# A change to a kernel

A Trainium2 kernel in Tile for eight cores. Each change is traced through the code before it is run; then its result is given, and at the end why.

## The inputs

From the reference program:

~~~python
D_MODEL = 1024
BATCH = 1
SEQ = 256
DEPTH = 1
DEC_BATCH = 1
DEC_SEQ = 2048
PAST_LEN = 512
GRID_W = 64
N_HEADS = 4
HEAD_DIM = 64
V_DIM = 2 * HEAD_DIM
ATTN_WIDTH = N_HEADS * V_DIM
QK_WIDTH = N_HEADS * 2 * HEAD_DIM
N_FOUR_GROUPS = 4
FOUR_GROUP = 128
FOUR_WIDTH = N_FOUR_GROUPS * FOUR_GROUP
PROJ_WIDTH = 2 * QK_WIDTH + ATTN_WIDTH + FOUR_WIDTH
MIX_WIDTH = ATTN_WIDTH + FOUR_WIDTH
D_FF = 4 * D_MODEL
ROPE_BASE = 10000.0
ROPE_AXIS_DIM = HEAD_DIM // 2
Q_BLOCK = 128
EPS = 1e-6
kernel_name = "hybrid_diffattn_fnet_prefix_dit_step"
_drawn_inputs = setup_float32
def setup_float32(seed: int = 0) -> dict:
    key = jax.random.key(0)
    ks = jax.random.split(key, 24)
    f32 = jnp.float32
    nrm = lambda k, shape, s: (jax.random.normal(k, shape, f32) * s)
    return {
        'x_prompt': nrm(ks[0], (BATCH, SEQ, D_MODEL), 1.0),
        'x_sample': nrm(ks[1], (DEC_BATCH, DEC_SEQ, D_MODEL), 1.0),
        'c': nrm(ks[2], (DEC_BATCH, D_MODEL), 1.0),
        'cache_k': nrm(ks[3], (DEC_BATCH, DEPTH, PAST_LEN, N_HEADS, 2, HEAD_DIM), 1.0),
        'cache_v': nrm(ks[4], (DEC_BATCH, DEPTH, PAST_LEN, N_HEADS, V_DIM), 1.0),
        'c_ctx': nrm(ks[5], (D_MODEL,), 1.0),
        'w_mod': nrm(ks[6], (DEPTH, D_MODEL, 6 * D_MODEL), 0.5 * D_MODEL ** -0.5),
        'b_mod': nrm(ks[7], (DEPTH, 6 * D_MODEL), 0.02),
        'norm1_g': 1.0 + nrm(ks[8], (DEPTH, D_MODEL), 0.02),
        'w_in': nrm(ks[9], (DEPTH, D_MODEL, PROJ_WIDTH), D_MODEL ** -0.5),
        'q_norm_g': 1.0 + nrm(ks[10], (DEPTH, HEAD_DIM), 0.02),
        'k_norm_g': 1.0 + nrm(ks[11], (DEPTH, HEAD_DIM), 0.02),
        'lambda_q1': nrm(ks[12], (DEPTH, HEAD_DIM), 0.1),
        'lambda_k1': nrm(ks[13], (DEPTH, HEAD_DIM), 0.1),
        'lambda_q2': nrm(ks[14], (DEPTH, HEAD_DIM), 0.1),
        'lambda_k2': nrm(ks[15], (DEPTH, HEAD_DIM), 0.1),
        'subln_g': 1.0 + nrm(ks[16], (DEPTH, V_DIM), 0.02),
        'w_four': nrm(ks[17], (DEPTH, N_FOUR_GROUPS, FOUR_GROUP, FOUR_GROUP), FOUR_GROUP ** -0.5),
        'w_out': nrm(ks[18], (DEPTH, MIX_WIDTH, D_MODEL), MIX_WIDTH ** -0.5),
        'norm2_g': 1.0 + nrm(ks[19], (DEPTH, D_MODEL), 0.02),
        'w1': nrm(ks[20], (DEPTH, D_MODEL, D_FF), D_MODEL ** -0.5),
        'w2': nrm(ks[21], (DEPTH, D_FF, D_MODEL), D_FF ** -0.5),
    }
def setup_float32(seed=0):
    import zlib
    import numpy as np
    out = dict(_drawn_inputs(seed))
    spreads = {}
    factors = {'cache_k': 4.783,
     'cache_v': 4.024,
     'norm1_g': 3.117,
     'q_norm_g': 8.0,
     'k_norm_g': 2.759,
     'lambda_q1': 8.0,
     'lambda_k1': 3.667,
     'lambda_q2': 64.0,
     'lambda_k2': 8.0,
     'subln_g': 23.943,
     'norm2_g': 6.17}
    for name, (base, spread) in spreads.items():
        noise = np.random.default_rng([zlib.crc32(name.encode()), seed]).standard_normal(out[name].shape)
        drawn = base * np.exp(spread * noise) if base else spread * noise
        out[name] = __import__('jax').numpy.asarray(drawn.astype(out[name].dtype))
    for name, factor in factors.items():
        out[name] = (out[name] * factor).astype(out[name].dtype)
    return out
def setup_inputs():
    return {k: jnp.asarray(v).astype(jnp.bfloat16) for k, v in setup_float32(0).items()}
~~~

## The kernel

This version passes the check below. Parts that the changes do not touch are left out, as marked.

~~~python
import math
import numpy as np
import ml_dtypes
from concourse import mybir
import concourse.bass as bass
from concourse.masks import make_identity
BF = mybir.dt.bfloat16
F32 = mybir.dt.float32
HF = mybir.dt.float16
ACTF = mybir.ActivationFunctionType
OP = mybir.AluOpType
AX = mybir.AxisListType
G8 = [list(range(8))]
EPS = 1e-6
LAM_INIT = 0.8 - 0.6 * math.exp(-0.3 * 0)
def input_shard_spec():
    hd = ("core_a", "core_b")
    al = ("core_a", "core_b", "hbm")
    return {
        "x_sample": (None, al, None),
        "cache_k": (None, None, None, hd, None, None),
        "cache_v": (None, None, None, hd, None),
        "w_four": (None, hd, None, None),
    }
def _tables():
# ... lines 26 to 42 left out
    N = 2048
# ... lines 44 to 68 left out
def kernel(tc, ins, outs):
# ... lines 70 to 82 left out
    with contextlib.ExitStack() as st:
        P = st.enter_context(tc.sbuf_pool(name="cst", bufs=1))
        W = st.enter_context(tc.sbuf_pool(name="wk", bufs=2))
        PS = st.enter_context(tc.psum_pool(name="ps", bufs=2))
        PA = st.enter_context(tc.psum_pool(name="pa", bufs=1))
# ... lines 88 to 91 left out
        KB = 1024
        W4 = {"pT": (0, 3), "ac": (6144, 2), "oo": (10304, 2), "to": (12352, 2), "sqo": (13376, 2), "on": (14400, 2), "rl": (10400, 2)}
        def R4T(shape, dt, name):
            off, bufs = W4[name]
            return R4.tile(shape, dt, name=name, tag=name, offset=off, bufs=bufs)
        place = {
# ... lines 98 to 105 left out
            "mixT": (R3, 9216), "bm": (R1, 80 * KB), "cr": (R1, 80 * KB + 1536), "vr": (R1, 80 * KB + 1792), "rope": (R2, 46 * KB), "snd_a": (R3, 13824), "rx_a": (R3, 13824 + 2048),
            "snd_c": (R3, 0), "rx_c": (R3, 2560), "x2T": (R3, 0),
        }
        place.update({"h2": (R4, 0), "sq2": (R4, 4640), "rb2": (R4, 9248), "sqf": (R4, 12704), "sqs": (R4, 13856)})
# ... lines 110 to 112 left out
        def T(shape, dt=BF, name=None):
            if name in place:
                pl, off = place[name]
                return pl.tile(shape, dt, name=name, tag=name, offset=off)
            return P.tile(shape, dt, name=name, tag=name)
        def tmp(shape, dt, name):
            off = {"sq": 0, "sqp": 53 * KB, "kn": 54 * KB, "t1": 56 * KB, "t2": 58 * KB, "qn": 54 * KB,
                   "sqh": 40 * KB, "lnh": 36 * KB, "rst": 32 * KB}[name]
            pl = R3 if name == "sq" else R1 if name in ("sqh", "lnh", "rst") else R2
            return pl.tile(shape, dt, name=name, tag=name, offset=off, bufs=1 if name == "sqp" else 2)
        PE_ = mybir.EngineType.PE
# ... lines 124 to 131 left out
        def rsqrt(out_ap, in_ap, inv_n):
            ln = W.tile([128, 288], F32, name="ln", tag="ln")
            n = in_ap.free_size()
            s.activation(ln[:, 0:n], in_ap, ACTF.Ln, scale=inv_n, bias=epsT[:])
            s.activation(out_ap, ln[:, 0:n], ACTF.Exp, scale=-0.5)
# ... lines 137 to 159 left out
        def load_sec(sec):
            dma(out=win[:, :, sec * 512:(sec + 1) * 512], in_=wind[:, :, sec * 512:(sec + 1) * 512])
# ... lines 162 to 175 left out
        v.memset(mb[:], 0.0)
        xT = T([128, 8, 288], BF, "xT")
        xpn = T([128, 1024], HF, "xpn")
        def transpose_rows(src, np_, dst, cp):
            pt = PS.tile([128, 1024], BF, name="tp", tag="tp", bufs=2)
            ptv_ = pt[:, 0:8 * np_].rearrange("p (k n) -> p k n", k=8)
            for k in range(8):
                t.transpose(ptv_[:, k, :], src[:, k * 128:(k + 1) * 128], ident[0:np_, 0:np_])
            cp(dst, ptv_)
        hT = T([128, 8, 256], HF, "hT")
        hpT = T([128, 8, 128], HF, "hpT")
        ALL_ = {PE_, mybir.EngineType.DVE, mybir.EngineType.Activation, mybir.EngineType.Pool, mybir.EngineType.SP}
        ms = tc.manual_schedule(engines=ALL_)
        ms.__enter__()
        for _ in range(8):
            wu = PS.tile([128, 2, 512], F32, name="sTw", tag="sT", bufs=2)
            t.matmul(wu[:, 0, :], lhsT=ones[:], rhs=ones[:].unsqueeze(1).to_broadcast([128, 4, 128]), start=True, stop=True)
        ptv = PS.tile([128, 1024], BF, name="tp", tag="tp", bufs=2)
# ... lines 194 to 197 left out
        s.activation(ev[:], ct[:], ACTF.Exp, scale=-1.0)
        v.tensor_scalar(ev[:], ev[:], 1.0, None, op0=OP.add)
        v.reciprocal(ev[:], ev[:])
        sil = T([128, 8, 2], BF, "sil")
        v.tensor_tensor(sil[:].rearrange("p k c -> p c k"), ct[:].rearrange("p (c k) -> p c k", c=2),
                        ev[:].rearrange("p (c k) -> p c k", c=2), op=OP.mult)
        def warm(n):
            for _ in range(n):
                wu = PS.tile([128, 2, 512], F32, name="sTw", tag="sT", bufs=2)
                t.matmul(wu[:, 0, :], lhsT=ones[:], rhs=ones[:].unsqueeze(1).to_broadcast([128, 4, 128]), start=True, stop=True)
# ... lines 208 to 213 left out
        ptx = PS.tile([128, 2, 512], F32, name="sTx", tag="sT", bufs=2)
# ... lines 215 to 218 left out
        pm = PS.tile([128, 512], F32, name="mm", tag="mm", bufs=2)
# ... lines 220 to 229 left out
        pth = [PS.tile([128, 1024], HF, name="tp", tag="tp", bufs=2) for _ in range(2)]
        ptn = [p_[:].rearrange("p (k n) -> p k n", k=4) for p_ in pth]
        for j in range(2):
            v.tensor_scalar(xn[:, j, :], xt[:, j, :], rsx[:, j:j + 1], None, op0=OP.mult)
            for k in range(8):
                t.transpose(ptn[k // 4][:, k % 4, j * 128:(j + 1) * 128], xn[:, j, k * 128:(k + 1) * 128], ident16[:])
        s.copy(xT[:, 0:4, 0:256], ptxv[:, 0:4, :])
        v.tensor_copy(xT[:, 4:8, 0:256], ptxv[:, 4:8, :])
        ptv = PS.tile([128, 512], F32, name="mm", tag="mm", bufs=2)
        ptv = ptv[:].bitcast(BF)
# ... lines 240 to 248 left out
        VE = T([128, 20, 130], BF, "VE")
# ... lines 250 to 285 left out
        modv = mods[:].rearrange("p r (j c) -> p (r j) c", c=2)
        modw = mods2[:].rearrange("p r (j c) -> p (r j) c", c=2)
        A1 = T([128, 8, 2], F32, "A1")
        A2 = T([128, 8, 2], F32, "A2")
        def scales(dst, mod, go):
            v.tensor_scalar(dst[:], mod, 1.0, None, op0=OP.add)
            v.tensor_tensor(dst[:], dst[:], vt[:, go:go + 8].unsqueeze(2).to_broadcast([128, 8, 2]), op=OP.mult)
        scales(A1, modv[:, 8:16, :], 0)
        for k in (0, 4, 1, 5, 2, 6, 3, 7):
# ... lines 295 to 297 left out
            else:
                v.tensor_scalar(hT[:, k, :], src, A1[:, k, 0:1], modv[:, k, 0:1], op0=OP.mult, op1=OP.add)
        snd_kq = T([128, 8, 384], HF, "snd_kq")
        rx_kq = T([128, 8, 384], HF, "rx_kq")
# ... lines 302 to 307 left out
        def h2v(ap):
            return ap.rearrange("p (h n) -> p h n", h=2)
        def qk_a(sec, hp, h):
            if h == 0:
                if sec == 1:
                    pk_ = PS.tile([128, 2, 512], F32, name="sTk", tag="sT", bufs=2)
                    pk_ = pk_[:, 0, :]
                else:
                    pk_ = PS.tile([128, 512], F32, name="mm", tag="mm", bufs=2)
# ... lines 317 to 327 left out
        def qk_b(sec, hp):
            ssb = PS.tile([128, 512], F32, name="tpr", tag="tp", bufs=2)
# ... lines 330 to 340 left out
        def qk_c(sec, hp):
            kn, t1 = qk_st[sec, hp]
            pr = PS.tile([128, 512], F32, name="tpr", tag="tp", bufs=2)
# ... lines 344 to 346 left out
            if sec == 1:
                ko_ = kqv[:, 2 * hp:2 * hp + 2, 0, 0:256]
                v.tensor_tensor(ko_, h2v(t1[:]), h2v(t2[:]), op=OP.add)
                g.tensor_copy(kqv[:, 2 * hp:2 * hp + 2, 1, 0:256], ko_)
            else:
                v.tensor_tensor(kqv[:, 2 * hp:2 * hp + 2, :, 256:384],
                                t1[:].rearrange("p (h x n) -> p h x n", h=2, x=2),
                                t2[:].rearrange("p (h x n) -> p h x n", h=2, x=2), op=OP.add)
        vf_ps = {}
        def vf(sec, dst, par, ks=range(8)):
            if ks[0] == 0:
                if sec == 2:
                    pp = PS.tile([128, 2, 512], F32, name="sTv", tag="sT", bufs=2)
                    pp = pp[:, 0, :]
                else:
                    pp = PS.tile([128, 512], F32, name="mm", tag="mm", bufs=2)
# ... lines 363 to 372 left out
        def send(sb, rb_, stream, kw):
            with tc.collective(stream=stream, replica_groups=G8, shared_outs=[rb_], sems=1) as cc:
                (r0,) = cc.sems
                cc.remote_dma_broadcast_einops(rb_, sb, remote_sem=r0, **kw)
                cc.wait_inc(r0, 16, acquire=[rb_])
        A2A = dict(rearrange="R p S f -> S p R f")
        AG = dict(repeat="R p f -> S p R f")
# ... lines 380 to 389 left out
        def prompt_proj():
            pp = PS.tile([128, 512], F32, name="tpr", tag="tp", bufs=2)
# ... lines 392 to 397 left out
            ss = W.tile([128, 8], F32, name="ssh", tag="ssh")
            v.reduce_sum(ss[:, 0:4], sq_[:], axis=AX.X)
            rs = W.tile([128, 8], F32, name="rsh", tag="rsh")
# ... lines 401 to 406 left out
        def prompt_rx():
            g.tensor_copy(VEp[:, 0, 0:128], snd_kv[:, 128:256])
            g.tensor_copy(fpr[:, 0, :], snd_kv[:, 256:384])
            other = rx_kv[:, bass.ds(head * 2 + 1 - half, 1), :].squeeze(1)
            g.tensor_copy(qkp[:, 1, 128:256], other[:, 384:512].bitcast(HF))
            g.tensor_copy(VEp[:, 1, 0:128], other[:, 128:256])
            g.tensor_copy(fpr[:, 1, :], other[:, 256:384])
        def prompt_tr():
            pt = PS.tile([128, 1024], HF, name="tp", tag="tp", bufs=2)
            for j in range(2):
                t.transpose(pt[:, j * 128:(j + 1) * 128], qkp[:, j, 128:256], ident16[:])
            t.transpose(pt[:, 256:384], qkp[:, 0, 0:128], ident16[:])
            v.tensor_copy(KTp[:].rearrange("p a b -> p (a b)"), pt[:, 0:256])
            v.tensor_copy(QTp[:], pt[:, 256:384])
# ... lines 421 to 427 left out
        def max_unit(qsel, ch, outs_):
            w = ch[0].free_size()
            for m in range(2):
                sp = PS.tile([128, 512], F32, name="tpr", tag="tp", bufs=2)
                t.matmul(sp[:, 0:w], lhsT=qsel[m], rhs=ch[m], start=True, stop=True)
                v.reduce_max(outs_[m], sp[:, 0:w], axis=AX.X)
        def put_max(mx, nqt, row):
            v.tensor_scalar(mb[:, 0:nqt, :].rearrange("p q (a b) -> p q a b", a=2)[:, :, :, 0], mx, -1.0, None, op0=OP.mult)
            tpm = PS.tile([128, 1024], HF, name="tp", tag="tp", bufs=2)
            for qt in range(nqt):
                t.transpose(tpm[0:64, qt * 128:(qt + 1) * 128], mb[:, qt, :], ident16[:])
            for m in range(2):
                v.tensor_copy(row[0:1, m, 0:nqt * 128], tpm[32 * m:32 * m + 1, 0:nqt * 128])
        def scores(q, nqt, K, k0, row=None, bias=None):
            wq = nqt * 128
            sT = PS.tile([128, 2, 2, 256], F32, name="sT", tag="sT", bufs=2)
# ... lines 444 to 455 left out
        def weigh(acc, pT, nqt, Vx, k0, nkt):
            for i in range(2):
                kt = k0 + i
                for m in range(2):
                    for qt in range(nqt):
                        t.matmul(acc[qt][:, m * 129:(m + 1) * 129], lhsT=pT[:, m, i, qt * 128:(qt + 1) * 128],
                                 rhs=Vx[:, kt, 0:129], start=(kt == 0 and m == 0), stop=(kt == nkt - 1),
                                 skip_group_check=True)
        def finish(acc, nqt, dests, st_, last=False):
# ... lines 465 to 471 left out
            rz = W.tile([128, 2, 2], F32, name="rz", tag="rz")
            zz = [a.rearrange("p (m e) -> p m e", m=2)[:, :, 128] for a in ac]
            oo = R4T([128, 2, 128], F32, "oo")
            sso = W.tile([128, 2], F32, name="sso", tag="sso")
            rso = W.tile([128, 2], F32, name="rso", tag="rso")
# ... lines 477 to 487 left out
            for qt in range(nqt):
                if st_ is not None:
                    zle = W.tile([128, 2], F32, name="zle", tag="zle")
                    v.tensor_scalar(zle[:], zz[qt], 1e36, None, op0=OP.is_le)
                    v.scalar_tensor_tensor(st_[:, qt, 0:2], zz[qt], 1e-30, zle[:], op0=OP.is_ge, op1=OP.mult)
                v.scalar_tensor_tensor(oo[:, qt, :], ac[qt][:, 0:128], rz[:, qt, 0:1], tos[qt][:], op0=OP.mult, op1=OP.add)
            def squares():
                for qt in range(nqt):
                    sqo = R4T([128, 128], F32, "sqo")
                    s.activation(sqo[:], oo[:, qt, :], ACTF.Square, accum_out=sso[:, qt:qt + 1])
            def scale():
                if st_ is not None:
                    v.tensor_scalar(st_[:, :, 2], sso[:, 0:nqt], 3e38, None, op0=OP.is_le)
                    if last:
                        flag()
                rsqrt(rso[:, 0:nqt], sso[:, 0:nqt], 1.0 / 128)
                for qt in range(nqt):
                    v.tensor_scalar(on[:, qt, :], oo[:, qt, :], rso[:, qt:qt + 1], None, op0=OP.mult)
            def tail():
                po = PS.tile([128, 1024], BF, name="tp", tag="tp", bufs=2)
                for qt in range(nqt):
                    t.transpose(po[:, qt * 128:(qt + 1) * 128], on[:, qt, :], ident[:])
                for qt in range(nqt):
                    d, shp = dests[qt]
                    src = po[:, qt * 128:(qt + 1) * 128]
                    if shp:
                        src = src.rearrange("p (o i) -> p o i", o=shp)
                    v.tensor_scalar(d, src, sub[:], None, op0=OP.mult)
# ... lines 516 to 545 left out
        pt = PS.tile([128, 1024], BF, name="tp", tag="tp", bufs=2)
# ... lines 547 to 555 left out
        pt2 = PS.tile([128, 512], F32, name="tpr", tag="tp", bufs=2)
        t.matmul(pt2[:, 0:2], lhsT=mmean[:], rhs=mxb[:], start=True, stop=True)
        v.reduce_sum(shift[:], pt2[:, 0:2], axis=AX.X)
        pth = PS.tile([128, 1024], HF, name="tp", tag="tp", bufs=2)
        for k in range(8):
            t.transpose(pth[:, k * 128:(k + 1) * 128], xpn[:, k * 128:(k + 1) * 128], ident16[:])
        for k in range(8):
            v.tensor_scalar(hpT[:, k, :], pth[:, k * 128:(k + 1) * 128], A1[:, k, 1:2], modv[:, k, 1:2], op0=OP.mult, op1=OP.add)
        vf(3, snd_f, 1, range(0, 3))
        lp = T([128, 2, 64], F32, "lp")
# ... lines 566 to 572 left out
        g.tensor_scalar(sub[:], vt[:, 16:17], 1.0 - LAM_INIT, None, op0=OP.mult)
        def consts_b():
            v.reduce_sum(ls[:], lp[:], axis=AX.X)
            s.activation(ls[:], ls[:], ACTF.Exp)
            v.tensor_tensor(nlam[:], ls[:, 1:2], ls[:, 0:1], op=OP.subtract)
            v.tensor_scalar(nlam[:], nlam[:], -LAM_INIT, None, op0=OP.add)
        gm = T([128, 4, 128], BF, "gm")
        v.memset(VE[:, :, 128:129], 1.0)
        v.memset(VEp[:, :, 128:129], 1.0)
        gt = T([1, 1], BF, "gt")
        chunks = [[KTc[m * 64:(m + 1) * 64, :] for m in range(2)]]
        for j in range(4):
            chunks.append([rx_kq[m * 64:(m + 1) * 64, 2 * j:2 * j + 2, 0:256] for m in range(2)])
        mxf = T([128, 2, 2, 5], F32, "mxf")
        mxr = T([128, 2, 2], F32, "mxr")
        rowq = T([1, 2, 256], HF, "rowq")
        rowp = T([1, 2, 128], HF, "rowp")
        def qsel(b, qt):
            return [rx_kq[m * 64:(m + 1) * 64, 2 * b + qt, 256:384] for m in range(2)]
        def qblk(b):
            return [rx_kq[m * 64:(m + 1) * 64, 2 * b:2 * b + 2, 256:384] for m in range(2)]
        def ktile(m, kt):
            if kt < 4:
                return KTc[m * 64:(m + 1) * 64, kt * 128:(kt + 1) * 128]
            r, j = divmod(kt - 4, 2)
            return rx_kq[m * 64:(m + 1) * 64, r, j * 128:(j + 1) * 128]
        v.tensor_copy(VE[:, 4:20, 0:128], rx_v[:].rearrange("p r (a e) -> p (r a) e", a=2))
        hold = {}
        def m2(j):
            pp = PS.tile([128, 512], F32, name="tpr", tag="tp", bufs=2)
            for k in range(8):
                t.matmul(pp[:, 0:2], lhsT=wm2[:, k, j * 128:(j + 1) * 128], rhs=sil[:, k, :], start=(k == 0), stop=False)
            t.matmul(pp[:, 0:2], lhsT=bm[0:1, 256 + j * 128:256 + (j + 1) * 128], rhs=ones[0:1, 0:2], start=False, stop=True)
            v.tensor_copy(modl2[:, 2 * j:2 * j + 2], pp[:, 0:2])
            if j == 3:
                send(modl2[:], mods2[:], "m2", AG)
        def f_ch():
            pg = PS.tile([128, 512], F32, name="tpr", tag="tp", bufs=2)
            for j in range(2):
                t.matmul(pg[:, j * 128:(j + 1) * 128], lhsT=dch[:, j, :], rhs=wf[:], start=True, stop=True)
            for j in range(4):
                v.tensor_scalar(gm[:, j, :], pg[:, (j // 2) * 128:(j // 2 + 1) * 128], 1.0 if j % 2 == 0 else -1.0, None, op0=OP.mult)
        def f_out():
            vf(3, snd_f, 1, range(3, 8))
            send(snd_f[:], rx_f[:], "f", A2A)
        uvp = T([128, 256], BF, "uvp")
        mxp = T([128, 1, 2], F32, "mxp")
        feo = T([128, 2, 4, 2, 128], BF, "feo")
        eo = [T([128, 2, 2, 256], BF, f"eo{p}") for p in range(2)]
        pst_ = {}
        def f_p1():
            pf = PS.tile([128, 512], F32, name="tpr", tag="tp", bufs=2)
            for j in range(2):
                t.matmul(pf[:, 0:256], lhsT=fpr[:, j, :], rhs=dftp[:, j, :], start=(j == 0), stop=(j == 1))
            v.tensor_copy(uvp[:], pf[:, 0:256])
        def f_p2():
            pf2 = PS.tile([128, 512], F32, name="tpr", tag="tp", bufs=2)
            t.matmul(pf2[:, 0:128], lhsT=gm[:, 0, :], rhs=uvp[:, 0:128], start=True, stop=False)
            t.matmul(pf2[:, 0:128], lhsT=gm[:, 3, :], rhs=uvp[:, 128:256], start=False, stop=True)
            v.tensor_copy(snd_c[:, :, 144:160], pf2[:, 0:128].rearrange("p (o i) -> p o i", o=8))
        def f_eo():
            rfv = rx_f[:].rearrange("p r (a e) -> p r a e", a=2)
            v.tensor_tensor(feo[:, 0], rfv[:, 0:4], rfv[:, 4:8], op=OP.add)
            v.tensor_tensor(feo[:, 1], rfv[:, 0:4], rfv[:, 4:8], op=OP.subtract)
            v.tensor_copy(gt[:], feo[0:1, 1, 0, 0, 0:1])
        def f_n(p, e):
            pe = PS.tile([128, 512], F32, name="tpr", tag="tp", bufs=2)
            for c in range(4):
                t.matmul(pe[:], lhsT=feo[:, p, c, e, :], rhs=dft[:, p, e, c, :], start=(c == 0), stop=(c == 3))
            v.tensor_copy(eo[p][:, e].rearrange("p a b -> p (a b)"), pe[:])
        def f_mix(p):
            py = PS.tile([128, 512], F32, name="tpr", tag="tp", bufs=2)
            for lh in range(2):
                oc, os_ = (0, 3) if lh == 0 else (1, 2)
                o = py[:, lh * 256:(lh + 1) * 256]
                t.matmul(o, lhsT=gm[:, 0, :], rhs=eo[p][:, 0, 0, :], start=True, stop=False)
                t.matmul(o, lhsT=gm[:, 3, :], rhs=eo[p][:, 0, 1, :], start=False, stop=False)
                t.matmul(o, lhsT=gm[:, oc, :], rhs=eo[p][:, 1, 0, :], start=False, stop=False)
                t.matmul(o, lhsT=gm[:, os_, :], rhs=eo[p][:, 1, 1, :], start=False, stop=True)
            v.tensor_copy(snd_c[:, :, p * 64:(p + 1) * 64], py[:].rearrange("p (r i) -> p r i", r=8))
        def p_s():
            max_unit([QTp[m * 64:(m + 1) * 64, :] for m in range(2)],
                     [KTp[m * 64:(m + 1) * 64].rearrange("p a b -> p (a b)") for m in range(2)],
                     [mxp[:, 0, m:m + 1] for m in range(2)])
        def p_put():
            put_max(mxp[:], 1, rowp)
        def p_sc():
            pst_["p"] = scores([QTp[m * 64:(m + 1) * 64, :] for m in range(2)], 1,
                               lambda m, kt: KTp[m * 64:(m + 1) * 64, kt, :], 0, row=rowp)
        def p_av():
            acc = [PS.tile([128, 512], F32, name="tpr", tag="tp", bufs=2)]
            weigh(acc, pst_["p"], 1, VEp, 0, 2)
            pst_["q"], pst_["m"], pst_["t"] = finish(acc, 1, [(snd_c[:, :, 128:144], 8)], None)
        def xo_t():
            transpose_rows(xo[:, :], 32, xT[:, :, 256:288], v.tensor_copy)
        def p_t():
            pst_["t"]()
        def p_q():
            pst_["q"]()
        def p_m():
            pst_["m"]()
        def c_send():
            send(snd_c[:], rx_c[:], "c", A2A)
        def attend(st_, before, fill, mid, post):
            steps = [(b, k0) for b in range(4) for k0 in range(0, 20, 2)]
            todo = {}
            for at, f in fill:
                todo.setdefault(at, []).append(f)
            acc, prev = None, []
            def back(b, k0, pT, at):
                nonlocal acc
                if k0 == 0:
                    acc = [PS.tile([128, 512], F32, name="mm", tag="mm", bufs=2) for _ in range(2)]
                weigh(acc, pT, 2, VE, k0, 20)
                if k0 == 18:
                    end = b == 3
                    sq_, md, tl = finish(acc, 2, [(snd_a[:, 2 * b + qt, :], 0) for qt in range(2)],
                                         st_[:, 2 * b:2 * b + 2, :], end)
                    if not end:
                        todo.setdefault(at + 2, []).append(sq_)
                        todo.setdefault(at + 3, []).append(md)
                        todo.setdefault(at + 5, []).append(tl)
                    else:
                        sq_()
                        for f in mid:
                            f()
                        md()
                        for f in post:
                            f()
                        tl()
            for at, (b, k0) in enumerate(steps):
                pT = scores(qblk(b), 2, ktile, k0, bias=shift[:])
                for f in before.get(at, []):
                    f()
                if len(prev) == 2:
                    back(*prev.pop(0), at)
                for f in todo.get(at, []):
                    f()
                prev.append((b, k0, pT))
            for p_ in prev:
                back(*p_, 40)
        def fallback():
            with tc.For_i(0, 8, 2) as i:
                qb = W.tile([128, 2, 128], HF, name="qb", tag="qb", bufs=1)
                v.tensor_copy(qb[:], rx_kq[:, bass.ds(i, 2), 256:384])
                for qt in range(2):
                    q1 = [qb[m * 64:(m + 1) * 64, qt, :] for m in range(2)]
                    for j in range(5):
                        max_unit(q1, chunks[j], [mxf[:, qt, m, j:j + 1] for m in range(2)])
                v.reduce_max(mxr[:], mxf[:], axis=AX.X)
                put_max(mxr[:], 2, rowq)
                q2 = [qb[m * 64:(m + 1) * 64, :, :] for m in range(2)]
                oT, zT = [PS.tile([128, 512], F32, name="mm", tag="mm", bufs=2) for _ in range(2)]
                for k0 in range(0, 20, 2):
                    pT = scores(q2, 2, ktile, k0, row=rowq)
                    for j in range(2):
                        kw = dict(start=(k0 + j == 0), stop=(k0 + j == 19))
                        t.matmul(oT[:], lhsT=VE[:, k0 + j, 0:128], rhs=pT[:, :, j, :], **kw)
                        t.matmul(zT[:], lhsT=ones[:], rhs=pT[:, :, j, :], **kw)
                ac = R4T([128, 2, 258], F32, "ac")
                av = ac[:, :, 0:256]
                v.reciprocal(av, zT[:].rearrange("p (m n) -> p m n", m=2))
                v.tensor_tensor(av, av, oT[:].rearrange("p (m n) -> p m n", m=2), op=OP.mult)
                ob = R4T([128, 2, 128], F32, "oo")
                o_ = ob[:].rearrange("p a b -> p (a b)")
                v.scalar_tensor_tensor(o_, av[:, 1, :], nlam[:], av[:, 0, :], op0=OP.mult, op1=OP.add)
                on = R4T([128, 2, 128], BF, "on")
                n_ = on[:].rearrange("p a b -> p (a b)")
                s.activation(n_, o_, ACTF.Square)
                pst = PS.tile([128, 512], F32, name="tpr", tag="tp", bufs=2)
                t.matmul(pst[:, 0:256], lhsT=ones[:], rhs=n_, start=True, stop=True)
                rf = R4T([128, 2, 258], F32, "ac")
                rsqrt(rf[:, 0, 0:256], pst[:, 0:256], 1.0 / 128)
                v.scalar_tensor_tensor(snd_a[:, bass.ds(i, 2), :].rearrange("p a b -> p (a b)"), o_, sub[:], rf[:, 0, 0:256],
                                       op0=OP.mult, op1=OP.mult)
        stat = T([128, 8, 3], F32, "stat")
        oki = T([1, 1], mybir.dt.int32, "oki")
        def flag():
            okb = T([128, 1], BF, "okb")
            v.tensor_reduce(okb[:], stat[:], axis=AX.XY, op=OP.min)
            pk = PS.tile([128, 512], F32, name="mm", tag="mm", bufs=2)
            t.matmul(pk[0:1, 0:1], lhsT=okb[:], rhs=ones[:, 0:1], start=True, stop=True)
            v.tensor_copy(oki[:], pk[0:1, 0:1])
        def kv_send():
            send(snd_kv[:], rx_kv[:], "kv", AG)
        wo = T([128, 8, 1024], BF, "wo")
        W1 = [T([128, 8, 512], BF, f"w1_{j}") for j in range(8)]
        def load_w1(j, gate):
            g.tensor_copy(W1[j][0:1, 0, 0:1], gate)
            dma(out=W1[j][:], in_=ins["w1"][0].rearrange("(k p) n -> p k n", p=128)[:, :, j * 512:(j + 1) * 512])
        def load_early():
            for j in (4, 5):
                load_w1(j, snd_f[0:1, 0, 0:1])
        def load_late():
            for k0 in (4, 0):
                g.tensor_copy(wo[0:1, k0, 0:1], gt[:])
                dma(out=wo[:, k0:k0 + 4, :], in_=ins["w_out"][0].rearrange("(k p) n -> p k n", p=128)[:, k0:k0 + 4, :])
            for j in (0, 1, 2, 3, 6, 7):
                load_w1(j, gt[:])
        mixT = T([128, 8, 288], BF, "mixT")
        mg = T([128, 8, 2], F32, "mg")
        x2T = T([128, 8, 288], F32, "x2T")
        COLS = ((0, 256, 0), (256, 288, 1))
        def mix_f():
            scales(A2, modw[:, 16:24, :], 8)
            rcv = rx_c[:].rearrange("p (h x) f -> p h x f", x=2)
            for par in range(2):
                v.tensor_copy(mixT[:, 4:8, par * 128:(par + 1) * 128].rearrange("p h (x i) -> p h x i", x=2),
                              rcv[:, :, :, par * 64:(par + 1) * 64])
            for j in range(2):
                v.tensor_copy(mixT[:, 4 * j:4 * j + 4, 256:288].rearrange("p h (x i) -> p h x i", x=2),
                              rcv[:, :, :, 128 + 16 * j:144 + 16 * j])
        def wo_mm(dm, pw, k0):
            for k in range(k0, k0 + 4):
                t.matmul(pw, lhsT=wo[:, k, dm * 128:(dm + 1) * 128], rhs=mixT[:, k, :], start=(k == k0), stop=(k == k0 + 3))
        def wo_ev(dm, pw, base):
            for (a0, a1, c) in COLS:
                v.scalar_tensor_tensor(x2T[:, dm, a0:a1], pw[:, a0:a1], mg[:, dm, c:c + 1], base[:, dm, a0:a1],
                                       op0=OP.mult, op1=OP.add)
        wop = {}
        def wo_fm(dm):
            if dm < 4:
                pw = PS.tile([128, 512], F32, name="tpr", tag="mm" if dm < 2 else "tp", bufs=2)
                wop[dm] = pw[:, 0:288]
            else:
                if dm % 2 == 0:
                    wop["s"] = PS.tile([128, 2, 512], F32, name="sTo", tag="sT", bufs=2)
                wop[dm] = wop["s"][:, dm % 2, 0:288]
            wo_mm(dm, wop[dm], 4)
        def wo_fl():
            wo_fm(3)
            for dm in (6, 7):
                for (a0, a1, c) in COLS:
                    s.activation(x2T[:, dm, a0:a1], wop[dm][:, a0:a1], ACTF.Copy, scale=modw[:, dm, c:c + 1])
        def wo_fv(dms):
            for dm in dms:
                wo_ev(dm, wop[dm], xT)
        ko = outs[2].rearrange("a b (x i) h m d -> i (a b h) x (m d)", x=2)
        vo = outs[3].rearrange("a b (x i) h e -> i (a b h) x e", x=2)
        rxk = rx_kv[:].rearrange("p (h x) f -> p h x f", x=2)
        W2 = []
        def load_w2(j):
            dma(out=W2[j][:], in_=ins["w2"][0].rearrange("(k p) n -> p k n", p=128)[:, 4 * j:4 * j + 4, :])
        def late_dma():
            for j in range(2):
                W2.append(T([128, 4, 1024], BF, f"w2_{j}"))
                g.tensor_copy(W2[j][0:1, 0, 0:1], snd_c[0:1, 0, 0:1])
                load_w2(j)
            for hd in range(4):
                dma(out=ko[:, hd], in_=rxk[:, hd, :, 0:128])
                dma(out=vo[:, hd], in_=rxk[:, hd, :, 128:256])
        fill = [(2, f_ch), (2, load_early), (3, consts_b), (4, prompt_proj), (5, kv_send), (7, f_eo), (7, xo_t),
                (7, prompt_rx), (8, load_late), (9, lambda: f_n(0, 0)), (10, lambda: f_n(0, 1)), (12, prompt_tr),
                (12, lambda: f_n(1, 0)), (13, lambda: f_n(1, 1)), (14, p_s), (16, p_put), (17, p_sc), (16, lambda: f_mix(0)),
                (18, p_av), (18, lambda: f_mix(1)), (20, p_q), (19, f_p1), (22, p_m), (20, f_p2),
                (24, p_t), (24, c_send), (25, late_dma), (34, mix_f)]
        fill += [(at, lambda j=j: m2(j)) for j, at in enumerate((2, 3, 5, 6))]
        attend(stat, {1: [f_out]}, fill, [lambda dm=dm: wo_fm(dm) for dm in range(4, 8)], [wo_fl])
        v.tensor_copy(mg[:], modw[:, 0:8, :])
        ms.__exit__(None, None, None)
        nok = nc.values_load(oki[0:1, 0:1], min_val=0, max_val=128)
        with tc.If(nok < 128):
            fallback()
        send(snd_a[:], rx_a[:], "a", A2A)
        ms = tc.manual_schedule(engines=ALL_)
        ms.__enter__()
        h2 = T([128, 8, 290], BF, "h2")
        sq2 = T([128, 8, 288], BF, "sq2")
        wo_fv((4, 5, 3))
        for dm in range(3):
            wo_fm(dm)
        wo_fv((0, 1, 2))
        v.tensor_copy(h2[:, :, 288:290], modw[:, 8:16, :])
        W2 += [T([128, 4, 1024], BF, f"w2_{j}") for j in range(2, 8)]
        po_ = {}
        sTs = [PS.tile([128, 2, 512], F32, name="sTo", tag="sT", bufs=2) for _ in range(2)]
        for i, dm in enumerate((0, 2, 5, 7)):
            po_[dm] = sTs[i % 2][:, i // 2, 0:288]
        for dm, tg in ((1, "tp"), (3, "mm"), (4, "tp"), (6, "mm")):
            q_ = PS.tile([128, 512], F32, name="po", tag=tg, bufs=2)
            po_[dm] = q_[:, 0:288]
        v.tensor_copy(mixT[:, 0:4, 0:256], rx_a[:].rearrange("p (h x) i -> p h (x i)", x=2))
        for j in range(2, 8):
            g.tensor_copy(W2[j][0:1, 0, 0:1], mixT[0:1, 0, 0:1])
            load_w2(j)
        g.tensor_tensor(x2T[:, 6:8, :], x2T[:, 6:8, :], xT[:, 6:8, :], op=OP.add)
        for dm in range(8):
            wo_mm(dm, po_[dm], 0)
            wo_ev(dm, po_[dm], x2T)
            s.activation(h2[:, dm, 0:256], x2T[:, dm, 0:256], ACTF.Copy, scale=A2[:, dm, 0:1])
            s.activation(h2[:, dm, 256:288], x2T[:, dm, 256:288], ACTF.Copy, scale=A2[:, dm, 1:2])
            if dm % 2:
                g.tensor_tensor(sq2[:, dm // 2, :], x2T[:, dm // 2, :], x2T[:, dm // 2, :], op=OP.mult)
        for dm in range(4, 8):
            s.activation(sq2[:, dm, :], x2T[:, dm, :], ACTF.Square)
        hid = T([128, 32, 288], BF, "hid")
        rb2 = T([128, 288], F32, "rb2")
        def w1_tile(f):
            if f == 4:
                pp = PS.tile([128, 2, 512], F32, name="sTm", tag="sT", bufs=2)
                return pp[:, 0, :]
            pp = PS.tile([128, 512], F32, name="mlp", tag="mm" if f % 2 else "tp", bufs=2)
            return pp[:]
        def w1_k(f, pp, k):
            t.matmul(pp[:, 0:290], lhsT=W1[f // 4][:, k, (f % 4) * 128:(f % 4 + 1) * 128], rhs=h2[:, k, :],
                     start=(k == 0), stop=(k == 7))
        def w1_mm(f):
            pp = w1_tile(f)
            for k in range(8):
                w1_k(f, pp, k)
            return pp
        def w1_ev(f, pp):
            bi = W.tile([128, 2], F32, name="bi", tag="bi")
            v.tensor_copy(bi[:], pp[:, 288:290])
            rl = R4T([128, 288], F32, "rl")
            v.tensor_tensor(rl[:], pp[:, 0:288], rb2[:], op=OP.mult)
            for (a0, a1, c) in ((0, 256, 0), (256, 288, 1)):
                v.tensor_scalar(rl[:, a0:a1], rl[:, a0:a1], bi[:, c:c + 1], 0.0, op0=OP.add, op1=OP.max)
            s.activation(hid[:, f, :], rl[:], ACTF.Square)
        first = [w1_tile(f) for f in range(4)]
        for f in range(3):
            for k in range(7):
                w1_k(f, first[f], k)
        for f in range(3):
            w1_k(f, first[f], 7)
        pst = PS.tile([128, 512], F32, name="rs2", tag="sT", bufs=2)
        for k in range(8):
            t.matmul(pst[:, 0:288], lhsT=ones[:], rhs=sq2[:, k, :], start=(k == 0), stop=(k == 7))
        rsqrt(rb2[:], pst[:, 0:288], 1.0 / 1024)
        for k in range(8):
            w1_k(3, first[3], k)
        first.append(w1_mm(4))
        for f in range(32):
            w1_ev(f, first[f] if f < 5 else pp)
            if 4 <= f < 31:
                pp = w1_mm(f + 1)
        ysl = T([128, 512], BF, "ysl")
        o0 = outs[0][0].rearrange("(h o i) d -> h i o d", h=2, o=8)
        o1 = outs[1][0].rearrange("(r i a) d -> i r a d", r=8, a=2)
        def w2_mm(dm, a0, a1, tag, pp=None, ks=range(32)):
            if pp is None:
                pp = PS.tile([128, 512], F32, name="mlp", tag=tag, bufs=2)
            for k in ks:
                t.matmul(pp[:, 0:a1 - a0], lhsT=W2[k // 4][:, k % 4, dm * 128:(dm + 1) * 128], rhs=hid[:, k, a0:a1],
                         start=(k == 0), stop=(k == 31))
            return pp
        def w2_ev(pp, dm, a0, a1, dst):
            yT = W.tile([128, 288], BF, name="yT", tag="yT")
            for (b0, b1, c) in ((a0, min(a1, 256), 0), (max(a0, 256), a1, 1)):
                if b0 < b1:
                    v.scalar_tensor_tensor(yT[:, b0:b1], pp[:, b0 - a0:b1 - a0], modw[:, 24 + dm, c:c + 1], x2T[:, dm, b0:b1],
                                           op0=OP.mult, op1=OP.add)
            po = PS.tile([128, 1024], BF, name="sTy", tag="sT", bufs=2)
            n = 0
            for b0 in range(a0, min(a1, 256), 128):
                t.transpose(po[:, n * 128:(n + 1) * 128], yT[:, b0:b0 + 128], ident[:])
                n += 1
            p0 = 32 * (dm // 2)
            if a1 > 256:
                t.transpose(po[p0:p0 + 32, 256:384], yT[:, 256:288], ident[:])
            if n:
                v.tensor_copy(dst, po[:, 0:n * 128].rearrange("p (a n) -> p a n", a=n))
            if a1 > 256:
                c0 = 256 + dm % 2 * 128
                s.copy(ysl[p0:p0 + 32, c0:c0 + 128], po[p0:p0 + 32, 256:384])
        hold_ = []
        def job(dm, a0, a1, dst, then=None):
            tag = "mm" if len(hold_) % 2 else "tp"
            pp = w2_mm(dm, a0, a1, tag, ks=range(8))
            if hold_ and hold_[-1] is not None:
                hold_[-1]()
            w2_mm(dm, a0, a1, tag, pp, range(8, 32))
            def done():
                w2_ev(pp, dm, a0, a1, dst)
                if then is not None:
                    then()
            hold_.append(done)
        def out_q(q, ys):
            ry = R1.tile([128, 8, 512], BF, name=f"ry{q}", tag=f"ry{q}", offset=8 * KB * q)
            send(ys[:].rearrange("p a n -> p (a n)"), ry[:], f"y{q}", AG)
            ryv = ry[:].rearrange("p r (a n) -> p r a n", a=2)
            for a in range(2):
                dma(out=o1[:, :, a, q * 256:(q + 1) * 256], in_=ryv[:, :, a, :])
        def out_h(q, a, ys, off):
            w = ys.free_size()
            ry = R1.tile([128, 8, w], BF, name=f"rz{q}{a}", tag=f"rz{q}{a}", offset=off)
            send(ys[:], ry[:], f"z{q}{a}", AG)
            dma(out=o1[:, :, a, q * 256:(q + 1) * 256], in_=ry[:, :, 0:256])
            if w > 256:
                for gr in range(4):
                    for hh in range(2):
                        p0 = 32 * gr + 16 * hh
                        dma(out=o0[hh][:, :, gr * 256:(gr + 1) * 256], in_=ry[p0:p0 + 16, :, 256:512])
        for q in range(2):
            ys = W.tile([128, 2, 256], BF, name="ys", tag="ys")
            for d2 in range(2):
                job(2 * q + d2, 0, 288, ys[:, :, d2 * 128:(d2 + 1) * 128], (lambda q=q, ys=ys: out_q(q, ys)) if d2 else None)
        for q, a, off in ((2, 1, 40), (2, 0, 16), (3, 1, 24), (3, 0, 44)):
            if (q, a) == (2, 0):
                yz = ysl
                for d2 in range(2):
                    job(6 + d2, 256, 288, None)
            else:
                yz = R1.tile([128, 256], BF, name="yz", tag="yz", offset=36 * KB, bufs=3)
            a0, a1 = (0, 128) if a == 0 else (128, 288 if q == 2 else 256)
            for d2 in range(2):
                job(2 * q + d2, a0, a1, yz[:, d2 * 128:(d2 + 1) * 128].unsqueeze(1),
                    (lambda q=q, a=a, yz=yz, off=off: out_h(q, a, yz, off * KB)) if d2 else None)
        hold_[-1]()
        ms.__exit__(None, None, None)
~~~

## The check

Each version is built for the chip and then run in the instruction-level simulator with its race detector on. The run must end, and the outputs must be finite and agree with the reference within bounds. A version can fail by a data race, a semaphore race, a deadlock, NaN or inf, wrong values, a read of memory that it has not written, or a refusal by the build. The simulator fills memory that was never written with NaN and refuses most reads of bytes that still belong to an earlier tile. Tile gives a tile its slot at its first write; tiles of one tag take their slots in the order in which the code first writes them, while other ready work may be reordered; a deadlock over slots is found when the kernel is built. The race detector takes semaphore waits and drains, with what follows from them, as order. Queue order serves between TensorE's matmuls and transposes, except in the row-tile case below; on another engine it does not order a compute instruction's write after an earlier compute instruction's read, whatever the distance. It also counts as data races, when nothing orders them, two engines on one PSUM bank and 32-partition quadrant, reads included; two matmuls from different row tiles of one tiling mode into one bank and quadrant; and two Pool instructions in which different Q7 cores both read or both write the same 16 partitions, the cores being counted from each operand's start partition. A wait on an engine's compute instruction covers its earlier compute instructions. Most reads of SBUF or PSUM bytes last written under another tensor's name are refused, padding included.

## Change 1, to the kernel above

~~~diff
--- before.py
+++ after.py
@@ -833,6 +833,7 @@
         nok = nc.values_load(oki[0:1, 0:1], min_val=0, max_val=128)
         with tc.If(nok < 128):
             fallback()
+            v.tensor_copy(mg[:], modw[:, 0:8, :])
         send(snd_a[:], rx_a[:], "a", A2A)
         ms = tc.manual_schedule(engines=ALL_)
         ms.__enter__()
~~~

### Trace

1. The diff has one hunk with one added line. Inside `with tc.If(nok < 128):`, after `fallback()`, stands `v.tensor_copy(mg[:], modw[:, 0:8, :])`. It writes SBUF tile `mg` ([128, 8, 2] F32, 64 bytes per partition) and reads columns 0:8 of `modw`, a view of `mods2`. No tile, PSUM bank, pool tag or explicit semaphore is added.

2. Who wrote the bytes read? `modw = mods2[:].rearrange("p r (j c) -> p (r j) c", c=2)`. The tile `mods2` is filled in `m2(j)` at j == 3 by `send(modl2[:], mods2[:], "m2", AG)`, which ends in `cc.wait_inc(r0, 16, acquire=[rb_])`. The fill entries for `m2` stand at steps 2, 3, 5 and 6, so j = 3 is emitted at step 6 of 40. `mix_f` reads `modw[:, 16:24, :]` at step 34, and the line after `attend` reads `modw[:, 0:8, :]`. The bytes have therefore arrived before the branch.

3. Could `mods2` have given up its bytes by then? After the branch the code still reads `modw[:, 8:16, :]` into `h2`, and `w2_ev` reads `modw[:, 24 + dm, c:c + 1]` in the last matmul stage. The tile is live across the branch, so the read finds bytes under their own name. Part of the `place` table is left out, but these later reads settle the liveness without it.

4. Is the destination live, and in its slot? `mg = T([128, 8, 2], F32, "mg")` is first written by `v.tensor_copy(mg[:], modw[:, 0:8, :])` just before `ms.__exit__`. That write is unconditional, so the slot is taken outside the branch. Its readers are in `wo_ev`, as `mg[:, dm, c:c + 1]`. The first `wo_ev` calls are in `wo_fv((4, 5, 3))`, after the branch and the send. `wo_fl` scales with `modw`, not `mg`. The live range of `mg` thus spans the branch.

5. Does the value change? Index by index, `mg[p, dm, c]` is written from `modw[p, dm, c]` for dm 0..7 and c 0..1, by the same expression as before. Nothing between the two copies writes `mods2`. When nok is 128 the new line is skipped and the first copy stands. When nok is below 128 the second copy writes identical numbers. `wo_ev` at dm = 0, 3 and 7 sees the same gate either way.

6. Is a write-after-write or read-after-write left open? Both copies are VectorE instructions, and the Trainium skill's VectorE page warns that the drain does not make a same-engine read after a write safe. Queue order alone is hence not enough. Here `mg` is an ordinary tile. Tile tracks its accesses and emits the waits; the added copy stands after the manual section was closed, with no critical section around it. The same kind of dependency already crosses this branch: `fallback` writes `snd_a` inside it, and `send(snd_a[:], ...)` reads it afterwards. No earlier reader of `mg` exists, so no write-after-read arises.

7. Do the neighbours in `fallback` touch these bytes? The last VectorE instruction there is `v.scalar_tensor_tensor(snd_a[:, bass.ds(i, 2), :]...)`, inside `tc.For_i(0, 8, 2)`, with trips i = 0, 2, 4, 6. It writes `snd_a` and reads `ob`, `sub` and `rf`. None of these is `mg` or `mods2`, all being live at once with them. The added copy lies after the loop, outside its back edge, and runs at most once.

8. Is the instruction legal? It has one SBUF input and an SBUF output over 128 partitions, with matching [128, 8, 2] shapes. It has no second SBUF input, so the two-quadrant hang condition cannot make it the first party; both operands start at partition 0. GpSimd descriptor work could only be delayed by a shared port.

9. Could cores taking different branches break the collective? `send(snd_a...)` is outside the branch on every core, and the new line touches no collective stream or remote semaphore. One extra local copy changes timing only.

10. Nothing found leads to a fault. The riskiest new access is the conditional rewrite of `mg` before `wo_ev`; it is closed by the unconditional earlier copy of the same `modw[:, 0:8, :]` together with Tile's tracking across the branch. The forecast is a redundant copy with unchanged outputs.

Verdict before the run: it passes the check (chance of passing: 95 in 100).

### Result

The version deadlocked.

~~~text
concourse.bass_interp.DeadlockException: Deadlock detected!
Tile tpr_1723 (needed by I-1708, BassTileConditionalBlock from kernel.py::834) is waiting for a slot of tag 'tp' of pool 'ps' (bufs=2); only 1 of that tag's slots is held (by tpr_1678), but this control-flow block can't start until as many are free as its body uses.
If the tiles on a line above must be live at the same time, raise bufs= for their tag or give some of them another tag.
Core 0, ins I-1940, InstRemoteDMABroadcastHostgenTriggerAnt from kernel.py::376 deadlocked waiting for instruction I-1935, InstTensorScalarPtr from kernel.py::746 to complete in instruction I-1940
Core 0, ins I-1941, InstRemoteWaitInc from kernel.py::377 deadlocked waiting for instruction I-1940, InstRemoteDMABroadcastHostgenTriggerAnt from kernel.py::376 to complete in instruction I-1941
Core 0, ins I-1946, InstTensorScalarPtr from kernel.py::790 deadlocked waiting for instruction I-1936, InstTensorCopy from kernel.py::836 to complete in instruction I-1946
Core 0, ins I-1947, InstTensorScalarPtr from kernel.py::790 deadlocked waiting for instruction I-1936, InstTensorCopy from kernel.py::836 to complete in instruction I-1947
Core 0, ins I-1947, InstTensorScalarPtr from kernel.py::790 deadlocked waiting for instruction I-1946, InstTensorScalarPtr from kernel.py::790 to start in instruction I-1947
Core 0, ins I-1948, InstTensorScalarPtr from kernel.py::790 deadlocked waiting for instruction I-1946, InstTensorScalarPtr from kernel.py::790 to start in instruction I-1948
~~~

## Trying a fix

The block at line 834 cannot start: `fallback` needs both slots of tag `tp`, and `tpr_1678` holds one. By the code this is the tile of `wo_fm(3)`, written in `wo_fl` and last read by `wo_fv((4, 5, 3))` behind the branch. Those reads, line 790 (I-1946 to I-1948), also take `mg`. Before the change they depended on nothing inside the block and could run ahead of it. The added copy, I-1936 at line 836, makes them wait for the block, closing the ring. The `sTo` tile of dm 4 and 5 is trapped alike, as `scores` uses `sT`. The repair must drain these tiles before the branch; more buffers would cost PSUM. The tiles of `wo_fm(0)` to `wo_fm(2)` are first written after `fallback`'s and need no move.

~~~diff
--- before.py
+++ after.py
@@ -830,4 +830,5 @@
         attend(stat, {1: [f_out]}, fill, [lambda dm=dm: wo_fm(dm) for dm in range(4, 8)], [wo_fl])
         v.tensor_copy(mg[:], modw[:, 0:8, :])
+        wo_fv((4, 5, 3))
         ms.__exit__(None, None, None)
         nok = nc.values_load(oki[0:1, 0:1], min_val=0, max_val=128)
@@ -840,5 +841,4 @@
         h2 = T([128, 8, 290], BF, "h2")
         sq2 = T([128, 8, 288], BF, "sq2")
-        wo_fv((4, 5, 3))
         for dm in range(3):
             wo_fm(dm)
~~~

The three evictions now read the first copy of `mg` and release `tp` and `sT` before the block, so nothing it needs waits for it. No tile or byte is added, and `x2T` is already placed by `wo_fl`. New is a write of `mg` in the branch after earlier reads; Tile should order it. The remaining risk is another `tp`, `mm` or `sT` tile live across the branch, of which the printed code shows none. Chance of passing: 90 in 100.

The patched version passed the check.

The pass bears out the ring over `tp`: with the three evictions ahead of the branch, the block gets its slots. One detail above needs correcting: `wo_fv((4, 5, 3))` makes six instructions, two for each dm. By the code's order, I-1946 to I-1948 are the first three of them, for dm 4 and 5. The two that read `tpr_1678` come last and take `mg` as well. The run does not test the `sT` hold alone, since `wo_fv((4, 5, 3))` moved whole, and the patched version was not run on a chip. The patch cures the fault and keeps the added copy. It places those evictions ahead of the branch. The three PSUM tags already fill all eight banks, so more buffers would not fit.

## Why change 1 failed

The rule that decides it is the message's: the block "can't start until as many are free as its body uses". A tile drained by an instruction that waits for the block can never give its slot to the block.

What protected these lines before the change was that the drains read an `mg` written ahead of the branch. They stood after it in the text, but could be ordered first, and must have been, since that version passes.

On a chip. The build stops while the instructions are being ordered, so no program exists and nothing reaches a chip.

The trace in hindsight. Step 4 saw that the first `mg` readers are `wo_fv((4, 5, 3))`, after the branch, and took this only as proof that `mg` is live. Step 6 then welcomed the dependency that closes the loop: "Tile tracks its accesses and emits the waits". Neither asked which PSUM slots those readers were holding. Step 6's parallel with `snd_a` is no support, because the send that waits there frees no PSUM slot. Step 9's "One extra local copy changes timing only" is false, and step 10's forecast falls with it.

Step 1 is right that no pool tag is added, but a copy between SBUF tiles can still decide when a slot of an existing tag is freed. Following `wop[3]` from `wo_fm` to `wo_ev`, and counting `tp` in `fallback`, would have shown one of two slots pinned across the block.

Step 6 also found that no earlier reader of `mg` exists. That holds for the version traced, but not for the patched version, where the branch's copy follows reads of `mg` and Tile has to order it after them.

Step 2 reached a sound end by a loose reason: `cc.wait_inc` only declares the count, and it is the later reads of `mods2` that wait for it.

To carry over. When a write is added inside a conditional block, list the later instructions that now wait for the block, directly or through another, and check whether any of them must run before a slot taken ahead of the block is freed, in a tag that the block's own body allocates.
